# A change to a kernel

A Trainium2 kernel in raw Bass. Each change is traced through the code before it is run; then its result is given, and at the end why.

## The inputs

From the reference program:

~~~python
D_MODEL = 1024
BATCH = 1
SEQ = 512
DEPTH = 1
DEC_BATCH = 8
DEC_SEQ = 4
PAST_LEN = 4096
PAGE_SIZE = 128
SB_HEADS = 8
SB_HEAD_DIM = 64
SB_WIDTH = SB_HEADS * SB_HEAD_DIM
SB_Q_BLOCK = 128
SB_BIAS_INIT = -6.0
HG_HEADS = 8
HG_DK = 64
HG_DV = 64
HG_WIDTH_K = HG_HEADS * HG_DK
HG_WIDTH_V = HG_HEADS * HG_DV
HG_CHUNK = 32
N_GROUPS = 4
EXPERTS_PER_GROUP = 8
N_EXPERTS = N_GROUPS * EXPERTS_PER_GROUP
TOP_K = 2
D_FF_EXPERT = 512
MOE_BLOCK = 64
RMS_EPS = 1e-6
D_IN = 3 * SB_WIDTH + 2 * HG_WIDTH_K + 2 * HG_WIDTH_V + 2 * D_MODEL
kernel_name = "hybrid_stickbreak_hgrn2_hmoe_step"
_drawn_inputs = setup_inputs
def setup_inputs(seed: int = 0) -> dict:
    key = jax.random.key(seed)
    ks = jax.random.split(key, 24)
    f32 = jnp.float32
    n_pages = PAST_LEN // PAGE_SIZE
    n_used = DEC_BATCH * n_pages
    n_pool = n_used + n_used // 4
    def nrm(k, shape, scale):
        return jax.random.normal(k, shape, f32) * scale
    return {
        "x_prompt": nrm(ks[0], (BATCH, SEQ, D_MODEL), 1.0),
        "x_sample": nrm(ks[1], (DEC_BATCH, DEC_SEQ, D_MODEL), 1.0),
        "cache_k": nrm(ks[2], (DEPTH, n_pool, PAGE_SIZE, SB_HEADS, SB_HEAD_DIM), 1.0),
        "cache_v": nrm(ks[3], (DEPTH, n_pool, PAGE_SIZE, SB_HEADS, SB_HEAD_DIM), 1.0),
        "page_table": jax.random.permutation(ks[4], n_pool)[:n_used].reshape(DEC_BATCH, n_pages).astype(jnp.int32),
        "state_hgrn": nrm(ks[5], (DEPTH, DEC_BATCH, HG_HEADS, HG_DK, HG_DV), 0.5),
        "norm1_w": 1.0 + nrm(ks[6], (DEPTH, D_MODEL), 0.01),
        "w_in": nrm(ks[7], (DEPTH, D_MODEL, D_IN), D_MODEL ** -0.5),
        "q_norm_w": 1.0 + nrm(ks[8], (DEPTH, SB_HEAD_DIM), 0.01),
        "k_norm_w": 1.0 + nrm(ks[9], (DEPTH, SB_HEAD_DIM), 0.01),
        "sb_bias": SB_BIAS_INIT + nrm(ks[23], (DEPTH, SB_HEADS), 0.1),
        "lb_logits": nrm(ks[10], (DEPTH + 1, HG_WIDTH_K), 0.1),
        "hg_norm_w": 1.0 + nrm(ks[11], (DEPTH, HG_DV), 0.01),
        "w_branch_a": nrm(ks[12], (DEPTH, SB_WIDTH, D_MODEL), SB_WIDTH ** -0.5),
        "w_branch_b": nrm(ks[13], (DEPTH, HG_WIDTH_V, D_MODEL), HG_WIDTH_V ** -0.5),
        "w_out": nrm(ks[14], (DEPTH, D_MODEL, D_MODEL), D_MODEL ** -0.5),
        "norm2_w": 1.0 + nrm(ks[15], (DEPTH, D_MODEL), 0.01),
        "w_group_router": nrm(ks[16], (DEPTH, D_MODEL, N_GROUPS), D_MODEL ** -0.5),
        "b_group_router": nrm(ks[17], (DEPTH, N_GROUPS), 0.01),
        "w_expert_router": nrm(ks[18], (DEPTH, D_MODEL, N_EXPERTS), D_MODEL ** -0.5),
        "b_expert_router": nrm(ks[19], (DEPTH, N_EXPERTS), 0.01),
        "w_gate_exp": nrm(ks[20], (DEPTH, N_EXPERTS, D_MODEL, D_FF_EXPERT), D_MODEL ** -0.5),
        "w_up_exp": nrm(ks[21], (DEPTH, N_EXPERTS, D_MODEL, D_FF_EXPERT), D_MODEL ** -0.5),
        "w_down_exp": nrm(ks[22], (DEPTH, N_EXPERTS, D_FF_EXPERT, D_MODEL), D_FF_EXPERT ** -0.5),
    }
def setup_inputs(seed=0):
    import zlib
    import numpy as np
    out = dict(_drawn_inputs(seed))
    spreads = {}
    factors = {'norm1_w': 2.885,
     'q_norm_w': 8.0,
     'k_norm_w': 5.229,
     'sb_bias': 13.775,
     'hg_norm_w': 7.348,
     'norm2_w': 3.977,
     'b_group_router': 41.04,
     'b_expert_router': 3.963}
    for name, (base, spread) in spreads.items():
        noise = np.random.default_rng([zlib.crc32(name.encode()), seed]).standard_normal(out[name].shape)
        drawn = base * np.exp(spread * noise) if base else spread * noise
        out[name] = jnp.asarray(drawn.astype(out[name].dtype))
    for name, factor in factors.items():
        out[name] = (out[name] * factor).astype(out[name].dtype)
    return out
~~~

## The kernel

This version passes the check below. Parts that the changes do not touch are left out, as marked.

~~~python
from contextlib import ExitStack
import concourse.bass as bass
from concourse import mybir
F32 = mybir.dt.float32
I32 = mybir.dt.int32
U32 = mybir.dt.uint32
ALU = mybir.AluOpType
ACT = mybir.ActivationFunctionType
P = 128
D = 1024
KD = D // P
SEQ = 512
NB = 8
TQ = 4
TS = NB * TQ
T = SEQ + TS
TH = T // 2
NT = 5
ROWS = [P] * 4 + [TS]
H = 8
DH = 64
# ... lines 22 to 32 left out
NE = 32
NG = 4
EG = NE // NG
FF = 512
FJ = FF // P
BLK = 64
KMAX = T // BLK
NOVF = 2 * T // BLK
NBLK = NE + NOVF
SCALE = float(DH) ** -0.5
# ... lines 43 to 48 stand in the diff
    return isinstance(b, int) and b == 0
class Chain:
    def __init__(self, eng, sem):
        self.eng, self.sem, self.n, self.base = eng, sem, 0, 0
    def __call__(self, ins):
        ins.then_inc(self.sem, 1)
        self.n += 1
    def wait(self):
        self.eng.wait_ge(self.sem, self.base + self.n)
def hybrid_step(nc, a):
    ctx = ExitStack()
    with ctx:
# ... lines 61 to 63 left out
        def S(name):
            if name not in signals:
                signals[name] = ctx.enter_context(nc.semaphore(name))
            return signals[name]
        ps = ctx.enter_context(nc.psum_tensor("ps", [P, 8, 512], F32))
        xg_dram = nc.dram_tensor("expert_rows", [NBLK * BLK, D], F32).ap()
        yg_dram = nc.dram_tensor("expert_outs", [NBLK * BLK, D], F32).ap()
        ident = sb("ident", [P, P])
        ones = sb("ones", [P, P])
        tri_ge = sb("tri_ge", [P, P])
        headones = sb("headones", [P, P])
        mask_lt = sb("mask_lt", [P, P])
# ... lines 76 to 88 left out
        eps = sb("eps", [P, 1])
        ss = sb("ss", [P, 8])
        rstd = sb("rstd", [P, 8])
        ss2 = sb("ss2", [P, 8])
        rstd2 = sb("rstd2", [P, 8])
# ... lines 94 to 96 left out
        h2 = mixers[:, 0:NT * D].rearrange("p (a b) -> p a b", a=NT)
        ARENA = 42240
        arena = sb("arena", [P, ARENA])
        def carve(off, *dims):
            n = 1
            for d in dims:
                n *= d
            assert off + n <= ARENA, (off, dims)
            v = arena[:, off:off + n]
            if len(dims) == 2:
                v = v.rearrange("p (a b) -> p a b", a=dims[0])
            if len(dims) == 3:
                v = v.rearrange("p (a b c) -> p a b c", a=dims[0], b=dims[1])
            return v
        def flat(v):
            return v.rearrange("p a b -> p (a b)")
# ... lines 113 to 160 left out
        mrg = carve(4096, KD, T)
        m_sa = carve(9092, 2, T)
        m_sb = carve(10180, 2, T)
        wab = [carve(0, CT, D), carve(28672, CT, D)]
        x2 = carve(32768, NT, D)
        gw = [[carve(19200 + 4096 * i + 2048 * e, KD, 256) for e in range(2)] for i in range(2)]
        WO_PARTS = [(12288, 6), (37888, 2)]
        wo = [arena[:, o + D * k:o + D * k + D] for o, n in WO_PARTS for k in range(n)]
# ... lines 169 to 176 stand in the diff
        m_hr = carve(M0 + 4096, 2, FF)
        m_h = carve(M0 + 5120, 2, FJ, BLK)
        m_y = carve(M0 + 5632, 2, D)
        wgv = [carve(0, KD, FF), carve(12288, KD, FF)]
# ... lines 181 to 187 stand in the diff
        x_tok = [a["x_prompt"][0, P * i:P * i + P, :] for i in range(4)] + [
            a["x_sample"].rearrange("b q d -> (b q) d")]
        w_in = a["w_in"][0].rearrange("(p k) n -> p k n", k=KD)
        w_br = [a[n][0].rearrange("(c p) n -> p c n", p=P) for n in ("w_branch_a", "w_branch_b")]
        CHUNKS = [("cols", qT), ("cols", kT), ("rows", vtok), ("cols", hqT), ("rows", ftok), ("rows", itok),
                  ("cols", gT)]
        JOBS = [(c, j) for c, (kind, _) in enumerate(CHUNKS) for j in range(4 if kind == "cols" else NT)]
        CHUNK_END = [max(n for n, (c, _) in enumerate(JOBS) if c == cc) + 1 for cc in range(len(CHUNKS))]
# ... lines 196 to 200 left out
        def each(v, n):
            return v.rearrange("p (a b) -> p a b", a=n)
        def diag3(off):
            return each(arena[:, off:off + 1536], 3)[:, :, 0:P]
        ps_attn = ps[:, 0:3, :].rearrange("p b c -> p (b c)")[:, 0:AZ]
        ps_h2 = ps[:, 4:6, :].rearrange("p b (k m) -> p (b k) m", k=4)
        kout_flat = kout.rearrange("p a b -> p (a b)")
        a_z_off, a_L_off = A0, A0 + 8960
        taken = [0]
# ... lines 210 to 225 stand in the diff
        block = ctx.enter_context(nc.Block())
        @block.sync
        def _(sp):
# ... lines 229 to 231 left out
            for c in range(len(CHUNKS)):
# ... lines 233 to 235 left out
                if c == 5:
# ... lines 237 to 239 left out
                    sp.dma_start(a["new_v_sample"][0].rearrange("b q h d -> (b q) (h d)"),
                                 vtok[0:TS, 4, :]).then_inc(S("rows_stored"), 16)
# ... lines 242 to 244 left out
                    sp.dma_start(a["new_k_sample"][0].rearrange("b q h d -> (b q) (h d)"),
                                 kout[0:TS, 4, :]).then_inc(S("rows_stored"), 16)
            def pages_of(n):
# ... lines 248 to 250 left out
                _, values = nc.values_load_multi_w_load_instructions(
# ... lines 252 to 294 left out
            for i in range(NT):
                sp.dma_start(x2[0:ROWS[i], i, :], x_tok[i]).then_inc(S("x_again"), 16)
# ... lines 297 to 299 left out
            for o, n in WO_PARTS:
                sp.dma_start(each(arena[:, o:o + D * n], n), w_out[:, k:k + n]).then_inc(S("w_out"), 16)
# ... lines 302 to 318 left out
            def down_weights(n):
                u = n % 2
                if n >= 2:
# ... lines 322 to 328 stand in the diff
            sp.wait_ge(S("h2_scattered"), 32 * NT)
            sp.wait_ge(S("logits"), NT)
            for n in range(NE):
# ... lines 332 to 338 left out
            novf = sp.value_load(tab[0:1, NOVF:NOVF + 1], min_val=0, max_val=NOVF)
            with sp.Fori(0, NOVF) as i:
                e = sp.value_load(tab[0:1, bass.ds(i, 1)], min_val=0, max_val=NE - 1)
# ... lines 342 to 353 left out
            for i in range(NT):
                sp.wait_ge(S("y_rows"), i + 1)
                dst = a["y_prompt"][0, P * i:P * i + P, :] if i < 4 else a["y_sample"].rearrange("b q d -> (b q) d")
                sp.dma_start(dst, x2[0:ROWS[i], i, :]).then_inc(S("rows_stored"), 16)
# ... lines 358 to 360 left out
        def _(pool):
# ... lines 362 to 370 left out
            chain.wait()
# ... lines 372 to 386 left out
            chain.wait()
# ... lines 388 to 396 left out
            chain.wait()
# ... lines 398 to 400 left out
            pool.dma_start(xg_dram[0:full * P, :].rearrange("(n p) d -> p n d", p=P),
                           flat(ybT)[:, 0:D].unsqueeze(1).to_broadcast([P, full, D])).then_inc(S("rows_zeroed"), 16)
# ... lines 403 to 405 left out
            pool.dma_start(extra, flat(ybT)[0:BLK, 0:D].unsqueeze(1).to_broadcast([BLK, NOVF, D])
                           ).then_inc(S("rows_zeroed"), 16)
            pool.wait_ge(S("attn_values"), H)
            nc.gpsimd.memset(flat(state[:, 0]), 0.0).then_inc(S("states_zero"), 1)
# ... lines 410 to 423 left out
            pool.wait_ge(S("x2"), 1)
            chain(nc.gpsimd.iota(gcol_i, pattern=[[1, NG], [0, EG]], base=0, channel_multiplier=0))
            chain(nc.gpsimd.iota(ecol_i, pattern=[[1, NE]], base=0, channel_multiplier=0))
            chain.wait()
            nc.gpsimd.tensor_copy(gcol, gcol_i).then_inc(S("counters"), 1)
# ... lines 429 to 435 stand in the diff
                            ap=slot_i[0:ROWS[i], 2 * i + k:2 * i + k + 1].bitcast(U32), axis=0),
                        in_=h2[0:ROWS[i], i, :], in_offset=None).then_inc(S("h2_scattered"), 16)
            pool.wait_ge(S("extra_table"), 1)
            novf = pool.value_load(tab[0:1, NOVF:NOVF + 1], min_val=0, max_val=NOVF)
# ... lines 440 to 443 left out
            for i in range(NT):
                for k in range(2):
                    pool.indirect_dma_start(
                        out=yg[0:ROWS[i], 2 * i + k, :], out_offset=None, in_=yg_dram,
                        in_offset=bass.IndirectOffsetOnAxis(
                            ap=slot_i[0:ROWS[i], 2 * i + k:2 * i + k + 1].bitcast(U32), axis=0)
                    ).then_inc(S(f"y_gathered_{i}"), 16)
        @block.tensor
        def _(pe):
            mm = nc.tensor.matmul
            turn = nc.tensor.transpose
            pe.wait_ge(S("constants"), 1)
            for i, r in enumerate(ROWS):
                pe.wait_ge(S("x_normed"), i + 1)
                for kk in range(2):
# ... lines 459 to 461 left out
                    for c in range(4):
                        cols = xt[0:r, i, :].rearrange("p (m k) -> p k m", k=KD)[:, 4 * kk + c, :]
# ... lines 464 to 551 left out
            def new_scores():
                pe.wait_ge(S("q_blocks"), 1)
                pe.wait_ge(S("projection_out"), len(JOBS))
                for c in range(CT):
                    own = qblk_of(0, 0, c)
                    own = bass.AP(own.tensor, own.offset,
# ... lines 558 to 560 left out
            def new_sums():
# ... lines 562 to 564 left out
                for sg in range(NSET):
                    for c in range(CT):
                        own = n_L[0:TS, 64 * c + 32 * sg:64 * c + 32 * sg + 32]
# ... lines 568 to 692 left out
            def hgrn(k):
# ... lines 694 to 726 left out
                elif k < 21:
                    if k == 18:
                        out_of_scores(4, 0, 0)
                        out_of_scores(4, 1, CT * TS).then_inc(S("hg_out"), 1)
# ... lines 731 to 734 left out
            def branch_product(m, e):
# ... lines 736 to 740 left out
                for k in range(KD if e < 2 else CT):
                    for hf in range(2):
                        cols = slice(TH * hf, TH * hf + TH)
# ... lines 744 to 781 left out
            pe.wait_ge(S("decoded"), NSET)
            for m in range(KD):
                for e in range(0 if m else 2, 4):
# ... lines 785 to 833 stand in the diff
            mm(ps[:, 5, NE + 1:NE + 2], ones[0:NE, :], r_ov[0:NE, 0:1], start=True, stop=True
               ).then_inc(S("list_sums"), 1)
            pe.wait_ge(S("extra_after"), 1)
            mm(ps[:, 4, 0:NOVF], ones[0:NE, :], r_ind[0:NE, :], start=True, stop=True).then_inc(S("list_sums"), 1)
            def rows_to_cols(n):
# ... lines 839 to 842 left out
                for k in range(KD):
                    cols = xg[0:BLK, u, :].rearrange("p (m k) -> p k m", k=KD)[:, k, :]
                    last = turn(ps[:, 0, BLK * k:BLK * k + BLK], cols, ident[0:BLK, 0:BLK])
                last.then_inc(S("rows_turned"), 1)
            def gate_up(n):
# ... lines 848 to 854 left out
                for k in range(KD):
                    mm(ps[0:BLK, 1 + u, :], xgT[:, u, k, :], wgv[u][:, k, :], start=k == 0, stop=k == KD - 1)
                    last = mm(ps[BLK:P, 1 + u, :], xgT[:, u, k, :], wuv[u][:, k, :], start=k == 0, stop=k == KD - 1)
                last.then_inc(S("gate_up"), 1)
            def turn_hidden(n):
                u = n % 2
                pe.wait_ge(S("hidden"), n + 1)
                cols = m_hr[0:BLK, u, :].rearrange("p (m j) -> p j m", j=FJ)
# ... lines 863 to 887 left out
            with pe.Fori(0, NOVF) as i:
                with pe.If(i < novf):
                    pe.wait_ge(S("extra_loaded"), (i + 1) * 64)
                    pe.sem_inc(S("pe_passed"), 1)
                    for k in range(KD):
                        cols = xg[0:BLK, 0, :].rearrange("p (m k) -> p k m", k=KD)[:, k, :]
# ... lines 894 to 902 left out
                    cols = m_hr[0:BLK, 0, :].rearrange("p (m j) -> p j m", j=FJ)
# ... lines 904 to 916 left out
        def _(act):
            fn = nc.scalar.activation
            def load(dst, src, signal):
                act.dma_start(dst, src).then_inc(S(signal), 16)
# ... lines 921 to 933 left out
            def projection_out(n):
# ... lines 935 to 940 left out
                else:
                    r = ROWS[j]
                    func, scale = (ACT.Exp, -1.0) if dst is ftok else (ACT.Copy, 1.0)
                    fn(dst[0:r, j, :], ps[0:r, bank, :], func, scale=scale).then_inc(S("projection_out"), 1)
            def head_roots(m):
                for c in range(CT):
# ... lines 947 to 949 left out
                    fn(each(rs[m][:, c, :], 2), ps[:, 2 * (c % 2):2 * (c % 2) + 2, 0:TH], ACT.Sqrt,
                       scale=1.0 / DH, bias=eps[:, :]).then_inc(S("head_roots"), 1)
# ... lines 952 to 1005 left out
            def hgrn(k):
# ... lines 1007 to 1015 left out
                elif k >= 21:
# ... lines 1017 to 1021 left out
                    fn(rs[2][:, c, :], rs[2][:, c, :], ACT.Exp, scale=-0.5).then_inc(S("head_roots"), 1)
                    if c == 0:
                        act.wait_ge(S("ib"), NB)
                        fn(flat(gs), flat(gT), ACT.Exp, scale=-1.0).then_inc(S("g_parts"), 1)
                    elif c < 3:
                        act.wait_ge(S("g_parts"), c)
                        if c == 1:
                            fn(flat(gs), flat(gs), ACT.Ln, bias=1.0).then_inc(S("g_parts"), 1)
                        else:
                            fn(flat(gs), flat(gs), ACT.Exp, scale=-1.0).then_inc(S("g_parts"), 1)
            def keys_out(n):
                for j in (0, 2):
# ... lines 1034 to 1036 left out
                    fn(d_kt[:, n % 2, :, P * j:P * j + P], each(ps[:, TURN, :], CT), ACT.Copy).then_inc(S("kT_act"), 1)
            def softplus_parts(m):
# ... lines 1039 to 1043 left out
                fn(d_z, ps[:, ZB, :], ACT.Identity, scale=SCALE, bias=d_c[:, 0:1]).then_inc(S("set_softplus"), 1)
# ... lines 1045 to 1049 left out
                fn(d_e, d_e, ACT.Exp, scale=-1.0).then_inc(S("set_softplus"), 1)
# ... lines 1051 to 1053 left out
                fn(d_ln, d_e, ACT.Ln, bias=1.0).then_inc(S("set_softplus"), 1)
            def set_weights(m):
                act.wait_ge(S("set_sums"), 2 * m + 2)
                fn(d_e, d_z, ACT.Exp).then_inc(S("set_weights"), 1)
            def weights_out(m):
# ... lines 1059 to 1061 left out
                fn(flat(d_at[:, m % 2]), ps[:, WB, :], ACT.Copy).then_inc(S("weights_out"), 1)
# ... lines 1063 to 1081 left out
            for m in range(KD):
                for e, dst in enumerate((m_sa, m_sb)):
                    act.wait_ge(S("branch_products"), 4 * m + e + 1)
                    if m >= 2:
                        act.wait_ge(S("merged"), m - 1)
                    fn(each(dst[:, m % 2, :], 2), ps[:, 2 * e:2 * e + 2, 0:TH], ACT.Sigmoid).then_inc(S("gates_read"), 1)
# ... lines 1088 to 1118 stand in the diff
                if n >= 2:
                    act.wait_ge(S("hidden"), n - 1)
                fn(m_s[0:BLK, u, :], ps[0:BLK, 1 + u, :], ACT.Silu).then_inc(S("silu"), 1)
            def y_out(n):
# ... lines 1123 to 1126 left out
                fn(m_y[:, u, 0:512], ps[:, 5 + u, :], ACT.Copy).then_inc(S("y_act"), 1)
                act.wait_ge(S("y_act"), n + 1)
                for hf in range(2):
                    act.dma_start(yg_dram[n * BLK:n * BLK + BLK, 512 * hf:512 * hf + 512],
                                  m_y[BLK * hf:BLK * hf + BLK, u, 0:512]).then_inc(S(f"out_stored_{u}"), 16)
# ... lines 1132 to 1139 left out
            novf = act.value_load(tab[0:1, NOVF:NOVF + 1], min_val=0, max_val=NOVF)
            with act.Fori(0, NOVF) as i:
                with act.If(i < novf):
# ... lines 1143 to 1146 left out
                    fn(m_y[0:BLK, 0, 0:512], ps[0:BLK, 5, :], ACT.Copy).then_inc(S("extra_act"), 1)
# ... lines 1148 to 1154 left out
        def _(dve):
            v = nc.vector
            chain = Chain(dve, S("vector_chain"))
            stt = v.scalar_tensor_tensor
# ... lines 1159 to 1167 left out
            for i, r in enumerate(ROWS):
                dve.wait_ge(S("row_roots"), i + 1)
                chain(v.reciprocal(rstd[0:r, i:i + 1], rstd[0:r, i:i + 1]))
                chain.wait()
# ... lines 1172 to 1179 left out
            def head_squares(m, xT):
                if m:
                    dve.wait_ge(S("head_sums"), 4 * m)
                v.tensor_tensor(flat(sq[m]), flat(xT), flat(xT), ALU.mult).then_inc(S("squares"), 1)
            def head_scaled(m, xT, c):
                dve.wait_ge(S("head_roots"), 4 * m + c + 1)
                chain(v.reciprocal(rs[m][:, c, :], rs[m][:, c, :]))
                chain.wait()
# ... lines 1188 to 1317 left out
            def sample_states(b):
                g = each(g_e[:, 0:CT * TS], CT)[:, :, TQ * b + TQ - 1:TQ * b + 2 * TQ:TQ].rearrange("p c b -> p b c")
                dve.wait_ge(S("sample_kv"), b + 2)
                own = state0[:, b:b + 2]
                chain(v.tensor_tensor(own, own, g.unsqueeze(3).to_broadcast([P, 2, CT, 64]), ALU.mult))
                chain.wait()
                own = own.rearrange("p b c k -> p (b c k)")
# ... lines 1325 to 1347 left out
            def hgrn(k):
# ... lines 1349 to 1376 left out
                else:
# ... lines 1378 to 1384 left out
                    elif c == 3:
                        chain.wait()
                        dve.wait_ge(S("heads_normed"), 3 * CT)
                        v.tensor_tensor(flat(ybT), flat(ybT), flat(gs), ALU.mult).then_inc(S("yb"), 1)
            def keys_out(n):
                for j in (1, 3):
# ... lines 1391 to 1393 left out
                    v.tensor_copy(d_kt[:, n % 2, :, P * j:P * j + P], each(ps[:, TURN + 1, :], CT)).then_inc(S("kT_dve"), 1)
            def losses(m):
# ... lines 1396 to 1401 left out
                chain.wait()
                start = d_c[:, 3:4] if m % NGRP else d_c[:, 1 + m // NGRP:2 + m // NGRP]
                v.tensor_tensor_scan(out=d_R[:, ::-1], data0=d_t[:, ::-1], data1=d_ln[:, ::-1], initial=start,
                                     op0=ALU.add, op1=ALU.add).then_inc(S("set_sums"), 1)
                dve.wait_ge(S("set_sums"), 2 * m + 1)
                v.tensor_tensor(d_z, d_z, d_R, ALU.subtract).then_inc(S("set_sums"), 1)
# ... lines 1408 to 1410 left out
            def decoded(sg):
                dve.wait_ge(S("values_turned"), sg + 1)
                for s in range(PER_SET):
                    b = PER_SET * sg + s
                    for e in range(2):
                        hs = slice(64 * e, 64 * e + 64)
                        own = 8 * s + 4 * e
# ... lines 1418 to 1444 left out
            for m in range(KD):
                dve.wait_ge(S("branch_products"), 4 * m + 3)
                dve.wait_ge(S("gates_read"), 2 * m + 2)
                v.tensor_tensor(each(mrg[:, m, :], 2), each(m_sa[:, m % 2, :], 2), ps[:, 4:6, 0:TH], ALU.mult
                                ).then_inc(S("branches_read"), 1)
                dve.wait_ge(S("branch_products"), 4 * m + 4)
                v.tensor_tensor(each(m_sb[:, m % 2, :], 2), each(m_sb[:, m % 2, :], 2), ps[:, 6:8, 0:TH], ALU.mult
                                ).then_inc(S("branches_read"), 1)
# ... lines 1453 to 1559 stand in the diff
                if n >= 2:
                    dve.wait_ge(S("gate_up"), n - 1)
                v.tensor_copy(flat(xgT[:, u]), ps[:, 0, :]).then_inc(S("xg_cols"), 1)
# ... lines 1563 to 1569 left out
            def hidden_cols(n):
# ... lines 1571 to 1574 left out
                v.tensor_copy(flat(m_h[:, u]), ps[:, 7, FJ * BLK * u:FJ * BLK * u + FJ * BLK]).then_inc(S("hidden_cols"), 1)
# ... lines 1576 to 1583 left out
            with dve.Fori(0, NOVF) as i:
                with dve.If(i < novf):
                    dve.wait_ge(S("extra_products"), extra_stage(i, 1))
                    v.tensor_copy(flat(xgT[:, 0]), ps[:, 0, :]).then_inc(S("extra_dve"), 1)
# ... lines 1588 to 1590 left out
                    v.tensor_copy(flat(m_h[:, 0]), ps[:, 7, 0:FJ * BLK]).then_inc(S("extra_dve"), 1)
                    dve.wait_ge(S("extra_products"), extra_stage(i, 4))
                    dve.wait_ge(S("extra_stored"), i * 16 + 16)
                    v.tensor_copy(m_y[0:BLK, 0, 512:D], ps[0:BLK, 6, :]).then_inc(S("extra_dve"), 1)
# ... lines 1595 to 1597 left out
            for i, r in enumerate(ROWS):
# ... lines 1599 to 1601 left out
                stt(out=x2[0:r, i, :], in0=yg[0:r, 2 * i + 1, :], scalar=wts[0:r, 2 * i + 1:2 * i + 2], in1=x2[0:r, i, :],
                    op0=ALU.mult, op1=ALU.add).then_inc(S("y_rows"), 1)
# ... lines 1604 to 1627 left out
~~~

## The check

Each version is built for the chip and then run in the instruction-level simulator with its race detector on. The run must end, and the outputs must be finite and agree with the reference within bounds. A version can fail by a data race, a semaphore race, a deadlock, NaN or inf, wrong values, a read of memory that it has not written, or a refusal by the build. The simulator fills memory that was never written with NaN and refuses most reads of bytes that still belong to an earlier tile. The race detector takes semaphore waits and drains, with what follows from them, as order. Queue order serves between TensorE's matmuls and transposes, except in the row-tile case below; on another engine it does not order a compute instruction's write after an earlier compute instruction's read, whatever the distance. It also counts as data races, when nothing orders them, two engines on one PSUM bank and 32-partition quadrant, reads included; two matmuls from different row tiles of one tiling mode into one bank and quadrant; and two Pool instructions in which different Q7 cores both read or both write the same 16 partitions, the cores being counted from each operand's start partition. A wait on an engine's compute instruction covers its earlier compute instructions. Most reads of SBUF or PSUM bytes last written under another tensor's name are refused, padding included.

## Change 1, to the kernel above

~~~diff
--- before.py
+++ after.py
@@ -43,6 +43,7 @@
 EPS = 1e-6
 BIG = 1e30
 AZ = 1280
+ORDER = [4, 0, 1, 2, 3]
 SB_OFF = [0, 512, 1024, 896]
 SB_LEN = [512, 384, 256, 128]
 def first(b):
@@ -169,8 +170,8 @@
         M0 = 24576
         h2T = carve(M0, 2, KD, P)
         w2r = carve(M0 + 2048, D)
-        wr = carve(M0 + 3072, KD, 36)
-        sqj = carve(M0 + 3360, D)
+        wr = carve(M0 + 3072, KD, 40)
+        sqj = carve(M0 + 3392, D)
         xg = carve(M0, 2, D)
         xgT = carve(M0 + 2048, 2, KD, BLK)
         m_s = carve(M0 + 3072, 2, FF)
@@ -181,7 +182,8 @@
         wuv = [carve(4096, KD, FF), carve(16384, KD, FF)]
         wdv = [carve(8192, FJ, D), carve(20480, FJ, D)]
         yg = carve(0, 2 * NT, D)
-        route = carve(39936, 1536)
+        ROUTE = 2304
+        route = carve(39936, ROUTE)
         tab = sb("tab", [P, 32], I32)
         slot_i = sb("slot_i", [P, 2 * NT], I32)
         wts = sb("wts", [P, 2 * NT])
@@ -210,16 +212,20 @@
         def small(n):
             o = taken[0]
             taken[0] += n
-            assert taken[0] <= 1536
+            assert taken[0] <= ROUTE
             return route[:, o:o + n]
         gcol_i, ecol_i = small(NE).bitcast(I32), small(NE).bitcast(I32)
-        gcol, ecol, r_b36, r_lg = small(NE), small(NE), small(NG + NE), small(NG + NE)
-        r_gl, r_gm, r_gi, r_em, r_ei = small(8), small(8), small(8).bitcast(U32), small(8), small(8).bitcast(U32)
-        r_ng, r_gf, r_ge, r_gs, r_e2, r_gap, r_t1 = (small(k) for k in (1, 1, NG, 1, 1, 1, 1))
-        r_m, r_n, r_el, r_j = small(NE), small(NE), small(NE), small(NE)
-        r_O = small(NE * NT)
-        r_Ok = small(2 * NT * NE).rearrange("p (a b) -> p a b", a=2 * NT)
-        r_rank, r_ov, r_cnt, r_base, r_ind, r_incl = (small(k) for k in (NE * NT, P, P, NE, NOVF, 1))
+        gcol, ecol, r_low, r_tops = small(NE), small(NE), small(NE), small(KMAX)
+        w2c, r_b = small(KD), small(40)
+        r_lg = small(NT * 40).rearrange("p (a b) -> p a b", a=NT)
+        r_gm, r_em = (small(8 * NT).rearrange("p (a b) -> p a b", a=NT) for _ in range(2))
+        r_gi, r_ei = (small(8 * NT).bitcast(U32).rearrange("p (a b) -> p a b", a=NT) for _ in range(2))
+        r_gf, r_ng, r_gap, r_e2, r_gs, r_t1 = (small(NT) for _ in range(6))
+        r_ge = small(NG * NT)
+        r_n, r_el = small(NE), small(NE)
+        r_O, r_S = small(NE * NT), small(NE * NT)
+        r_Ok, r_j = (small(2 * NT * NE).rearrange("p (a b) -> p a b", a=2 * NT) for _ in range(2))
+        r_rank, r_ov, r_cnt, r_more, r_base, r_ind, r_incl = (small(k) for k in (NE * NT, P, 1, KMAX, NE, NOVF, 1))
         r_EI, r_RK, r_BK = small(2 * NT), small(2 * NT), small(2 * NT)
         def extra_stage(i, k):
             return 4 * i + 4 + k
@@ -322,7 +328,7 @@
                     sp.wait_ge(S("down"), n - 1)
                 sp.dma_start(wdv[u], a["w_down_exp"][0, n].rearrange("(p j) d -> p j d", j=FJ)
                              ).then_inc(S(f"w_down_exp_{u}"), 16)
-            sp.wait_ge(S("mixed"), NT)
+            sp.wait_ge(S("mixed"), 2 * NT)
             for n in range(2):
                 gate_up_weights(n)
                 down_weights(n)
@@ -429,7 +435,7 @@
             nc.gpsimd.tensor_copy(ecol, ecol_i).then_inc(S("counters"), 1)
             pool.wait_ge(S("rows_zeroed"), 48)
             pool.wait_ge(S("slots"), 1)
-            for i in range(NT):
+            for i in ORDER:
                 for k in range(2):
                     pool.indirect_dma_start(
                         out=xg_dram, out_offset=bass.IndirectOffsetOnAxis(
@@ -785,49 +791,72 @@
                     branch_product(m, e)
             pe.wait_ge(S("merged"), KD)
             pe.wait_ge(S("w_out"), 16 * len(WO_PARTS))
-            def mix(i):
+            def mix_samples():
+                for k in range(KD):
+                    for j in range(4):
+                        last = mm(ps[32 * j:32 * j + 32, 0, 0:256], mrg[:, k, SEQ:T], wo[k][:, 256 * j:256 * j + 256],
+                                  start=k == 0, stop=k == KD - 1)
+                last.then_inc(S("mixed"), 2)
+            def mix(p, hf, ks):
+                i = ORDER[p]
+                for k in ks:
+                    last = mm(ps[:, 2 * (p % 2) + hf, :], mrg[:, k, P * i:P * i + P], wo[k][:, 512 * hf:512 * hf + 512],
+                              start=k == 0, stop=k == KD - 1)
+                    if k == KD - 1:
+                        last.then_inc(S("mixed"), 1)
+            def turn_x2(p):
+                i = ORDER[p]
                 r = ROWS[i]
-                if i >= 2:
-                    pe.wait_ge(S("x2"), i - 1)
+                pe.wait_ge(S("x2"), 2 * p + 2)
+                if p:
+                    pe.wait_ge(S("x2_cols"), p)
+                    pe.wait_ge(S("x2_cols_act"), p)
                 for k in range(KD):
-                    for hf in range(2):
-                        last = mm(ps[0:r, 2 * (i % 2) + hf, :], mrg[:, k, P * i:P * i + r], wo[k][:, 512 * hf:512 * hf + 512],
-                                  start=k == 0, stop=k == KD - 1)
-                last.then_inc(S("mixed"), 1)
-            def turn_h2(i):
+                    cols = x2[0:r, i, :].rearrange("p (m k) -> p k m", k=KD)[:, k, :]
+                    last = turn(ps[:, 4 + k // 4, P * (k % 4):P * (k % 4) + r], cols, ident[0:r, 0:r])
+                last.then_inc(S("x2_turned"), 1)
+            def router(p):
+                r = ROWS[ORDER[p]]
+                pe.wait_ge(S("x2_cols"), p + 1)
+                pe.wait_ge(S("x2_cols_act"), p + 1)
+                if p == 0:
+                    pe.wait_ge(S("router_weights"), 1)
+                if p >= 2:
+                    pe.wait_ge(S("logits_read"), p - 1)
+                for k in range(KD):
+                    last = mm(ps[0:r, 6, 64 * (p % 2):64 * (p % 2) + 40], h2T[:, p % 2, k, 0:r], wr[:, k, :],
+                              start=k == 0, stop=k == KD - 1)
+                last.then_inc(S("logits"), 1)
+            def listed(p):
+                return r_O[:, NE * ORDER[0]:NE * ORDER[0] + NE] if p == 1 else r_S[:, NE * p:NE * p + NE]
+            def ranks(p):
+                i = ORDER[p]
                 r = ROWS[i]
-                pe.wait_ge(S("h2"), i + 1)
-                if i:
-                    pe.wait_ge(S("h2_cols"), i)
-                for k in range(KD):
-                    cols = h2[0:r, i, :].rearrange("p (m k) -> p k m", k=KD)[:, k, :]
-                    last = turn(ps[:, 4 + k // 4, P * (k % 4):P * (k % 4) + r], cols, ident[0:r, 0:r])
-                last.then_inc(S("h2_turned"), 1)
-            def router(i):
-                r = ROWS[i]
-                pe.wait_ge(S("h2_cols"), i + 1)
-                if i:
-                    pe.wait_ge(S("logits_read"), i)
-                for k in range(KD):
-                    last = mm(ps[0:r, 6, 0:NG + NE], h2T[:, i % 2, k, 0:r], wr[:, k, :], start=k == 0, stop=k == KD - 1)
-                last.then_inc(S("logits"), 1)
-            for i in range(NT + 2):
-                if i < NT:
-                    mix(i)
-                if i == 2:
-                    pe.wait_ge(S("router_inputs"), 80)
-                if i >= 2:
-                    router(i - 2)
-                if 1 <= i <= NT:
-                    turn_h2(i - 1)
-            pe.wait_ge(S("chosen"), NT)
-            for i, r in enumerate(ROWS):
-                for j in range(i + 1):
-                    lhs = mask_lt[0:r, 0:r] if j == i else ones[0:ROWS[j], 0:r]
-                    mm(ps[0:r, 7, NE * i:NE * i + NE], lhs, r_O[0:ROWS[j], NE * j:NE * j + NE], start=j == 0, stop=j == i)
-            for j, r in enumerate(ROWS):
-                last = mm(ps[0:NE, 6, 0:P], r_O[0:r, NE * j:NE * j + NE], ones[0:r, :], start=j == 0, stop=j == NT - 1)
-            last.then_inc(S("list_sums"), 1)
+                pe.wait_ge(S("chosen"), p + 1)
+                last = mm(ps[0:r, 7, NE * i:NE * i + NE], mask_lt[0:r, 0:r], r_O[0:r, NE * i:NE * i + NE],
+                          start=True, stop=p == 0)
+                if p:
+                    last = mm(ps[0:r, 7, NE * i:NE * i + NE], ones[:, 0:r], listed(p), start=False, stop=True)
+                return last
+            mix_samples()
+            for p in range(1, NT):
+                if p >= 2:
+                    pe.wait_ge(S("x2"), 2 * p - 3)
+                mix(p, 0, range(4))
+                turn_x2(p - 1)
+                mix(p, 0, range(4, KD))
+                router(p - 1)
+                if p >= 2:
+                    pe.wait_ge(S("x2"), 2 * p - 2)
+                    ranks(p - 2)
+                mix(p, 1, range(KD))
+            turn_x2(NT - 1)
+            ranks(NT - 2)
+            router(NT - 1)
+            ranks(NT - 1)
+            last = r_O[:, NE * ORDER[-1]:NE * ORDER[-1] + NE]
+            mm(ps[0:NE, 7, 256:257], last, ones[:, 0:1], start=True, stop=False)
+            mm(ps[0:NE, 7, 256:257], listed(NT - 1), ones[:, 0:1], start=False, stop=True).then_inc(S("list_sums"), 1)
             pe.wait_ge(S("extra_blocks"), 1)
             mm(ps[:, 5, 0:NE], r_ov[0:NE, :], mask_lt[0:NE, 0:NE], start=True, stop=True)
             mm(ps[0:NE, 5, NE:NE + 1], tri_le[0:NE, 0:NE], r_ov[0:NE, 0:1], start=True, stop=True)
@@ -1088,31 +1117,35 @@
             act.wait_ge(S("branch_products"), 4 * KD)
             load(w2r[:, :], a["norm2_w"].to_broadcast([P, D]), "router_inputs")
             act.wait_ge(S("merged"), KD)
+            act.wait_ge(S("route_zero"), 1)
+            load(w2c, a["norm2_w"][0].rearrange("(p k) -> p k", k=KD), "router_inputs")
             load(wr[:, :, 0:NG], a["w_group_router"][0].rearrange("(p k) n -> p k n", k=KD), "router_inputs")
-            load(wr[:, :, NG:NG + NE], a["w_expert_router"][0].rearrange("(p k) n -> p k n", k=KD), "router_inputs")
-            act.wait_ge(S("route_zero"), 1)
-            load(r_b36[:, 0:NG], a["b_group_router"].to_broadcast([P, NG]), "router_inputs")
-            load(r_b36[:, NG:NG + NE], a["b_expert_router"].to_broadcast([P, NE]), "router_inputs")
-            def norm2(i):
+            load(wr[:, :, 8:8 + NE], a["w_expert_router"][0].rearrange("(p k) n -> p k n", k=KD), "router_inputs")
+            load(r_b[:, 0:NG], a["b_group_router"].to_broadcast([P, NG]), "router_inputs")
+            load(r_b[:, 8:8 + NE], a["b_expert_router"].to_broadcast([P, NE]), "router_inputs")
+            nc.scalar.preload_act_table_set("natural_log_exp_and_others")
+            def row_scale(p):
+                i = ORDER[p]
                 r = ROWS[i]
-                act.wait_ge(S("x2"), i + 1)
-                if i:
-                    act.wait_ge(S("row_squares"), NT + i)
+                act.wait_ge(S("x2"), 2 * p + 2)
+                if p:
+                    act.wait_ge(S("row_squares"), NT + p)
                 fn(sqj[0:r, :], x2[0:r, i, :], ACT.Square, accum_out=ss2[0:r, i:i + 1]).then_inc(S("row_squares"), 1)
-                act.wait_ge(S("row_inverses"), 1 + i)
-                fn(rstd2[0:r, i:i + 1], rstd2[0:r, i:i + 1], ACT.Sqrt).then_inc(S("row_scales"), 1)
-            def router_exps(i):
-                r = ROWS[i]
-                act.wait_ge(S("group_max"), i + 1)
-                fn(r_ge[0:r, :], r_gl[0:r, 0:NG], ACT.Exp, bias=r_ng[0:r, :], accum_out=r_gs[0:r, :]
-                   ).then_inc(S("group_sum"), 1)
-                act.wait_ge(S("expert_gap"), i + 1)
-                fn(r_e2[0:r, :], r_gap[0:r, :], ACT.Exp).then_inc(S("expert_ratio"), 1)
-            for i in range(NT + 2):
-                if i < NT:
-                    norm2(i)
-                if i >= 2:
-                    router_exps(i - 2)
+                act.wait_ge(S("x2_turned"), p + 1)
+                if p >= 2:
+                    act.wait_ge(S("logits"), p - 1)
+                fn(h2T[:, p % 2, 4:8, 0:r], each(ps[:, 5, :], 4)[:, :, 0:r], ACT.Copy).then_inc(S("x2_cols_act"), 1)
+                act.wait_ge(S("row_squares"), NT + p + 1)
+                fn(rstd2[0:r, i:i + 1], ss2[0:r, i:i + 1], ACT.Ln, scale=1.0 / D, bias=eps[0:r, :]).then_inc(S("row_logs"), 1)
+                act.wait_ge(S("row_logs"), p + 1)
+                fn(rstd2[0:r, i:i + 1], rstd2[0:r, i:i + 1], ACT.Exp, scale=-0.5).then_inc(S("row_scales"), 1)
+            for p in range(NT):
+                row_scale(p)
+            act.wait_ge(S("gaps"), NT)
+            for i, r in enumerate(ROWS):
+                fn(r_ge[0:r, NG * i:NG * i + NG], r_lg[0:r, i, 0:NG], ACT.Exp, bias=r_ng[0:r, i:i + 1],
+                   accum_out=r_gs[0:r, i:i + 1]).then_inc(S("group_sum"), 1)
+            fn(r_e2, r_gap, ACT.Exp).then_inc(S("expert_ratio"), 1)
             def silu(n):
                 u = n % 2
                 act.wait_ge(S("gate_up"), n + 1)
@@ -1453,107 +1486,117 @@
                 dve.wait_ge(S("branches_read"), 2 * m + 2)
                 v.tensor_tensor(mrg[:, m, :], mrg[:, m, :], m_sb[:, m % 2, :], ALU.add).then_inc(S("merged"), 1)
             dve.wait_ge(S("merged"), KD)
-            v.memset(route, 0.0).then_inc(S("route_zero"), 1)
-            dve.wait_ge(S("x_again"), 16 * NT)
-            def norm2(i):
+            chain(v.memset(route, 0.0))
+            chain(v.memset(flat(wr), 0.0))
+            chain.wait()
+            chain(v.memset(r_low, -BIG))
+            v.memset(r_b[:, NG:8], -BIG).then_inc(S("route_zero"), 1)
+            def step(ins):
+                chain(ins)
+                chain.wait()
+            def added(p, hf):
+                dve.wait_ge(S("mixed"), 2 * p + hf + 1)
+                own = x2[:, ORDER[p], 512 * hf:512 * hf + 512]
+                v.tensor_tensor(own, own, ps[:, 2 * (p % 2) + hf, :], ALU.add).then_inc(S("x2"), 1)
+            def samples_added():
+                dve.wait_ge(S("mixed"), 2)
+                for j in range(4):
+                    own = x2[0:TS, 4, 256 * j:256 * j + 256]
+                    last = v.tensor_tensor(own, own, ps[32 * j:32 * j + 32, 0, 0:256], ALU.add)
+                last.then_inc(S("x2"), 2)
+            def x2_cols(p):
+                r = ROWS[ORDER[p]]
+                dve.wait_ge(S("x2_turned"), p + 1)
+                if p >= 2:
+                    dve.wait_ge(S("logits"), p - 1)
+                v.tensor_copy(h2T[:, p % 2, 0:4, 0:r], each(ps[:, 4, :], 4)[:, :, 0:r]).then_inc(S("x2_cols"), 1)
+            def normed(p):
+                i = ORDER[p]
                 r = ROWS[i]
-                dve.wait_ge(S("mixed"), i + 1)
-                v.tensor_tensor(each(x2[0:r, i, :], 2), each(x2[0:r, i, :], 2), ps[0:r, 2 * (i % 2):2 * (i % 2) + 2, :],
-                                ALU.add).then_inc(S("x2"), 1)
-                dve.wait_ge(S("row_squares"), NT + i + 1)
-                chain(v.tensor_scalar(rstd2[0:r, i:i + 1], ss2[0:r, i:i + 1], 1.0 / D, EPS, ALU.mult, ALU.add))
-                chain.wait()
-                v.reciprocal(rstd2[0:r, i:i + 1], rstd2[0:r, i:i + 1]).then_inc(S("row_inverses"), 1)
-                dve.wait_ge(S("row_scales"), 1 + i)
-                dve.wait_ge(S("router_inputs"), 80)
-                dve.wait_ge(S("x2"), i + 1)
+                dve.wait_ge(S("row_scales"), p + 1)
                 stt(out=h2[0:r, i, :], in0=x2[0:r, i, :], scalar=rstd2[0:r, i:i + 1], in1=w2r[0:r, :],
                     op0=ALU.mult, op1=ALU.mult).then_inc(S("h2"), 1)
-            def step(ins):
-                chain(ins)
-                chain.wait()
-            def h2_cols(i):
+            def choose(p):
+                i = ORDER[p]
                 r = ROWS[i]
-                dve.wait_ge(S("h2_turned"), i + 1)
-                if i >= 2:
-                    dve.wait_ge(S("logits"), i - 1)
-                v.tensor_copy(h2T[:, i % 2, :, 0:r], ps_h2[:, :, 0:r]).then_inc(S("h2_cols"), 1)
-            def choose(i):
-                r = ROWS[i]
-                dve.wait_ge(S("logits"), i + 1)
-                g, x = slice(0, r), slice(NG, NG + NE)
-                v.tensor_tensor(r_lg[g, :], ps[g, 6, 0:NG + NE], r_b36[g, :], ALU.add).then_inc(S("logits_read"), 1)
-                dve.wait_ge(S("logits_read"), i + 1)
-                chain(v.memset(r_gl[g, NG:8], -BIG))
-                step(v.tensor_copy(r_gl[g, 0:NG], r_lg[g, 0:NG]))
-                step(v.max(r_gm[g, :], r_gl[g, :]))
-                chain(v.max_index(r_gi[g, :], r_gm[g, :], r_gl[g, :]))
-                v.tensor_scalar(r_ng[g, :], r_gm[g, 0:1], -1.0, None, ALU.mult).then_inc(S("group_max"), 1)
-                chain.wait()
-                step(v.tensor_copy(r_gf[g, :], r_gi[g, 0:1]))
-                step(v.tensor_scalar(r_m[g, :], gcol[g, :], r_gf[g, :], None, ALU.is_equal))
-                chain(v.tensor_scalar(r_n[g, :], r_m[g, :], BIG, -BIG, ALU.mult, ALU.add))
-                step(v.tensor_tensor(r_el[g, :], r_lg[g, x], r_m[g, :], ALU.mult))
-                step(v.tensor_tensor(r_el[g, :], r_el[g, :], r_n[g, :], ALU.add))
-                step(v.max(r_em[g, :], r_el[g, :]))
-                chain(v.max_index(r_ei[g, :], r_em[g, :], r_el[g, :]))
-                v.tensor_tensor(r_gap[g, :], r_em[g, 1:2], r_em[g, 0:1], ALU.subtract).then_inc(S("expert_gap"), 1)
-                chain.wait()
-                step(v.tensor_copy(r_EI[g, 2 * i:2 * i + 2], r_ei[g, 0:2]))
+                g = slice(0, r)
+                x = r_lg[g, i, 8:8 + NE]
+                dve.wait_ge(S("logits"), p + 1)
+                dve.wait_ge(S("row_scales"), p + 1)
+                stt(out=r_lg[g, i, :], in0=ps[g, 6, 64 * (p % 2):64 * (p % 2) + 40], scalar=rstd2[g, i:i + 1], in1=r_b[g, :],
+                    op0=ALU.mult, op1=ALU.add).then_inc(S("logits_read"), 1)
+                dve.wait_ge(S("logits_read"), p + 1)
+                step(v.max(r_gm[g, i, :], r_lg[g, i, 0:8]))
+                step(v.max_index(r_gi[g, i, :], r_gm[g, i, :], r_lg[g, i, 0:8]))
+                step(v.tensor_copy(r_gf[g, i:i + 1], r_gi[g, i, 0:1]))
+                step(stt(out=r_n[g, :], in0=gcol[g, :], scalar=r_gf[g, i:i + 1], in1=r_low[g, :],
+                         op0=ALU.not_equal, op1=ALU.mult))
+                step(v.tensor_tensor(r_el[g, :], r_n[g, :], x, ALU.add))
+                step(v.max(r_em[g, i, :], r_el[g, :]))
+                step(v.max_index(r_ei[g, i, :], r_em[g, i, :], r_el[g, :]))
+                step(v.tensor_copy(r_EI[g, 2 * i:2 * i + 2], r_ei[g, i, 0:2]))
                 for k in range(2):
                     chain(v.tensor_scalar(r_Ok[g, 2 * i + k, :], ecol[g, :], r_EI[g, 2 * i + k:2 * i + k + 1], None, ALU.is_equal))
                 chain.wait()
                 v.tensor_tensor(r_O[g, NE * i:NE * i + NE], r_Ok[g, 2 * i, :], r_Ok[g, 2 * i + 1, :], ALU.add
                                 ).then_inc(S("chosen"), 1)
-                dve.wait_ge(S("group_sum"), i + 1)
-                dve.wait_ge(S("expert_ratio"), i + 1)
-                step(v.tensor_scalar(r_t1[g, :], r_e2[g, :], 1.0, None, ALU.add))
-                step(v.tensor_tensor(r_t1[g, :], r_t1[g, :], r_gs[g, :], ALU.mult))
-                step(v.reciprocal(wts[g, 2 * i:2 * i + 1], r_t1[g, :]))
-                step(v.tensor_tensor(wts[g, 2 * i + 1:2 * i + 2], wts[g, 2 * i:2 * i + 1], r_e2[g, :], ALU.mult))
-            for i in range(NT + 2):
-                if i < NT:
-                    norm2(i)
-                if 1 <= i <= NT:
-                    h2_cols(i - 1)
-                if i == 2:
-                    dve.wait_ge(S("router_inputs"), 80)
-                    dve.wait_ge(S("counters"), 2)
-                if i >= 2:
-                    choose(i - 2)
+                if 0 < p < NT - 1:
+                    dve.wait_ge(S("chosen"), p + 1)
+                    before = r_O[:, NE * ORDER[0]:NE * ORDER[0] + NE] if p == 1 else r_S[:, NE * p:NE * p + NE]
+                    step(v.tensor_tensor(r_S[:, NE * p + NE:NE * p + 2 * NE], before, r_O[:, NE * i:NE * i + NE], ALU.add))
+                chain(v.tensor_scalar(r_ng[g, i:i + 1], r_gm[g, i, 0:1], -1.0, None, ALU.mult))
+                v.tensor_tensor(r_gap[g, i:i + 1], r_em[g, i, 1:2], r_em[g, i, 0:1], ALU.subtract).then_inc(S("gaps"), 1)
+            dve.wait_ge(S("x_again"), 16 * NT)
+            samples_added()
+            dve.wait_ge(S("router_inputs"), 96)
+            v.tensor_tensor(wr, wr, w2c.unsqueeze(2).to_broadcast([P, KD, 40]), ALU.mult).then_inc(S("router_weights"), 1)
+            dve.wait_ge(S("counters"), 2)
+            chain(v.tensor_scalar(r_tops, ecol[:, 0:KMAX], float(BLK), float(BLK), ALU.mult, ALU.add))
+            for p in range(1, NT):
+                x2_cols(p - 1)
+                added(p, 0)
+                normed(p - 1)
+                choose(p - 1)
+                added(p, 1)
+            x2_cols(NT - 1)
+            choose(NT - 1)
+            normed(NT - 1)
             dve.wait_ge(S("list_sums"), 1)
-            step(v.tensor_copy(r_cnt[0:NE, :], ps[0:NE, 6, 0:P]))
-            step(v.tensor_scalar(r_ov[0:NE, :], r_cnt[0:NE, :], float(BLK), None, ALU.is_gt))
-            for k in range(2, KMAX + 1):
-                add = stt(out=r_ov[0:NE, :], in0=r_cnt[0:NE, :], scalar=float(BLK * k), in1=r_ov[0:NE, :],
-                          op0=ALU.is_gt, op1=ALU.add)
-                if k < KMAX:
-                    step(add)
-            add.then_inc(S("extra_blocks"), 1)
+            step(v.tensor_copy(r_cnt[0:NE, :], ps[0:NE, 7, 256:257]))
+            step(v.tensor_tensor(r_more[0:NE, :], r_tops[0:NE, :], r_cnt[0:NE, :].to_broadcast([NE, KMAX]), ALU.is_lt))
+            step(v.tensor_reduce(r_incl[0:NE, :], r_more[0:NE, :], mybir.AxisListType.X, ALU.add))
+            v.tensor_copy(r_ov[0:NE, :], r_incl[0:NE, :].to_broadcast([NE, P])).then_inc(S("extra_blocks"), 1)
             chain(v.tensor_copy(r_rank[:, 0:NE * 4], ps[:, 7, 0:NE * 4]))
-            chain(v.tensor_copy(r_rank[0:TS, NE * 4:NE * 5], ps[0:TS, 7, NE * 4:NE * 5]))
+            step(v.tensor_copy(r_rank[0:TS, NE * 4:NE * 5], ps[0:TS, 7, NE * 4:NE * 5]))
+            pairs = r_Ok.rearrange("p (a b) n -> p a b n", b=2)
+            sums = r_j.rearrange("p (a b) n -> p a b n", b=2)
+            step(v.tensor_tensor(sums, pairs, each(r_rank, NT).unsqueeze(2).to_broadcast([P, NT, 2, NE]), ALU.mult))
+            step(v.tensor_reduce(r_RK, r_j, mybir.AxisListType.X, ALU.add))
             dve.wait_ge(S("list_sums"), 2)
-            chain(v.tensor_copy(r_base[:, :], ps[:, 5, 0:NE]))
-            chain(v.tensor_copy(r_incl[0:NE, :], ps[0:NE, 5, NE:NE + 1]))
-            chain(v.tensor_copy(tab[0:1, NOVF:NOVF + 1], ps[0:1, 5, NE + 1:NE + 2]))
-            chain.wait()
-            v.tensor_scalar(r_ind[0:NE, :], ecol[0:NE, 0:NOVF], r_incl[0:NE, :], None, ALU.is_ge).then_inc(S("extra_after"), 1)
-            for i, r in enumerate(ROWS):
-                for k in range(2):
-                    col = slice(2 * i + k, 2 * i + k + 1)
-                    step(v.tensor_tensor_reduce(r_j[0:r, :], r_Ok[0:r, 2 * i + k, :], r_rank[0:r, NE * i:NE * i + NE], 1.0, 0.0,
-                                                ALU.mult, ALU.add, r_RK[0:r, col]))
-                    step(v.tensor_tensor_reduce(r_j[0:r, :], r_Ok[0:r, 2 * i + k, :], r_base[0:r, :], 1.0, 0.0,
-                                                ALU.mult, ALU.add, r_BK[0:r, col]))
+            step(v.tensor_copy(r_base[:, :], ps[:, 5, 0:NE]))
+            step(v.tensor_tensor(r_j, r_Ok, r_base.unsqueeze(1).to_broadcast([P, 2 * NT, NE]), ALU.mult))
+            step(v.tensor_reduce(r_BK, r_j, mybir.AxisListType.X, ALU.add))
             step(v.tensor_tensor(r_BK, r_BK, r_EI, ALU.subtract))
             step(v.tensor_scalar(r_BK, r_BK, float(BLK), float((NE - 1) * BLK), ALU.mult, ALU.add))
             step(stt(out=r_BK, in0=r_RK, scalar=float(BLK), in1=r_BK, op0=ALU.is_ge, op1=ALU.mult))
             step(v.tensor_tensor(r_RK, r_RK, r_BK, ALU.add))
             step(stt(out=r_RK, in0=r_EI, scalar=float(BLK), in1=r_RK, op0=ALU.mult, op1=ALU.add))
             v.tensor_copy(slot_i[:, :], r_RK).then_inc(S("slots"), 1)
+            chain(v.tensor_copy(r_incl[0:NE, :], ps[0:NE, 5, NE:NE + 1]))
+            chain(v.tensor_copy(tab[0:1, NOVF:NOVF + 1], ps[0:1, 5, NE + 1:NE + 2]))
+            chain.wait()
+            v.tensor_scalar(r_ind[0:NE, :], ecol[0:NE, 0:NOVF], r_incl[0:NE, :], None, ALU.is_ge).then_inc(S("extra_after"), 1)
             dve.wait_ge(S("list_sums"), 3)
             step(v.tensor_scalar(r_ov[0:1, 0:NOVF], ps[0:1, 4, 0:NOVF], float(NE - 1), None, ALU.min))
             v.tensor_copy(tab[0:1, 0:NOVF], r_ov[0:1, 0:NOVF]).then_inc(S("extra_table"), 1)
+            dve.wait_ge(S("group_sum"), NT)
+            dve.wait_ge(S("expert_ratio"), 1)
+            by_choice = wts[:, :].rearrange("p (a b) -> p b a", b=2)
+            step(v.tensor_scalar(r_t1, r_e2, 1.0, None, ALU.add))
+            step(v.tensor_tensor(r_t1, r_t1, r_gs, ALU.mult))
+            step(v.reciprocal(r_t1, r_t1))
+            chain(v.tensor_copy(by_choice[:, 0, :], r_t1))
+            step(v.tensor_tensor(by_choice[:, 1, :], r_t1, r_e2, ALU.mult))
             def cols_out(n):
                 u = n % 2
                 dve.wait_ge(S("rows_turned"), n + 1)
~~~

### Trace

1. The hunks in order.
   - `ORDER` added.
   - `wr` widened to 40 columns; `sqj` moved by 32.
   - `route` grows to 2304; the router scratch is laid out per block, `[.., NT]`.
   - SP waits for `mixed` at 2*NT.
   - Pool scatters in `ORDER`.
   - PE: `mix_samples` in bank 0, `mix` in banks 0 to 3, transposes of `x2` in banks 4 and 5, logits in bank 6, ranks and counts in bank 7.
   - ACT: six router loads, half of the column copies, Ln and Exp for the row scale, and the softmax exponentials at the end.
   - DVE: the matching adds, `choose`, running sums `r_S`, batched slot arithmetic, and batched weights into `wts`.

2. Space. `small` takes 64 + 96 + 8 = 168, then 48 (216), 200 (416), 80 (496), 80 (576), 30 (606), 20 (626), 64 (690), 320 (1010), 640 (1650), 347 (1997) and 30 (2027). This is under 2304, and 39936 + 2304 = 42240 = `ARENA`. `wr` is 27648 to 27968 and `sqj` 27968 to 28992. The latter crosses `wab[1]` at 28672, but ACT waits for `merged` at KD, which follows all branch products. Earlier users of the grown tail of `route` are in left-out lines.

3. `mixed` and `x2` counts. `mix_samples` adds 2, then each of 8 halves adds 1, total 10 = 2*NT. `added(1, 0)` waits for 3 and `added(4, 1)` for 10. `x2` goes to 2 after the samples, 3 and 4 for p=1, and 10 at the end. `mix(2, 0)` rewrites bank 0 after `x2 >= 1`, reachable only by the samples' increment. `mix(3, 0)` waits for 3 (bank 2 read), and `mix(4, 1)` for 6 (bank 1 read). The reuse is guarded.

4. Do the interleaved groups in `mix_samples` clear each other? Output partitions 0, 32, 64 and 96 are different quadrants, and the Trainium skill's PSUM page makes `first_mm` act per bank and quadrant. They are independent. DVE reads `ps[32 * j:...]` against `x2[0:TS]`, one PSUM and one SBUF input, so the rule on two SBUF inputs is not touched.

5. Can `router(1)` write bank 6 while DVE reads logits 0 there? It has no `logits_read` wait at p=1. `turn_x2(1)` before it waits for `x2 >= 4`, the increment of `added(1, 1)`, which DVE issues after `choose(0)`. A wait on that instruction covers the earlier read. At p=4, `turn_x2(4)` waits for 10, after `choose(3)`. Bank 6 stays safe.

6. Banks 4 and 5. `turn_x2(p)` waits for both copy semaphores at p, and each reader waits for `x2_turned`. `h2T[:, p % 2]` is rewritten at p=2 after `logits >= 1`. Both halves are awaited by `router`.

7. Ranks. `chosen >= p + 1` also covers `r_S`, since its slice for p is written in `choose(p - 1)`. For p=1 `listed` reads 128 rows of block 4's `r_O`; rows 32 to 127 are zero from `v.memset(route, 0.0)`. p=2 uses O4+O0; p=4 uses slice 128:160. Each rank group finishes before another start in bank 7. The final count sums block 3 and `r_S` slice 4, all five blocks.

8. Progress. PE p=1 needs `x2 >= 2` and `router_weights`. DVE gives both after the 96 of `router_inputs` (six loads of 16). DVE then needs `x2_turned` 1, `mixed` 3, `logits` 1 and `mixed` 4, issued by PE without a further DVE wait inside that trip. The last trip ends with `x2` at 10, then `turn_x2(4)`, `ranks(3)` on `chosen >= 4`, and `router(4)`. No cycle.

9. Router values. `w2c` is folded into `wr` in the same `(p k)` layout as the transposes. Columns 4 to 7 have weight 0 and bias -1e30. `r_low` times not_equal gives 0 or -1e30. `r_tops` is 64 to 512, so the overflow count equals the removed loop's. Everything is finite here.

10. Slot arithmetic. `r_j` is rewritten only after a chained reduce. `r_incl` is reused after `list_sums >= 2`, which depends on `extra_blocks`, issued by its reader. DVE's bank 5 reads precede `extra_after`, which PE awaits. SP, Pool and PE waits keep their totals.

11. Final weights use all partitions: `step(v.tensor_scalar(r_t1, r_e2, 1.0, None, ALU.add))`, then times `r_gs`, then `v.reciprocal(r_t1, r_t1)`. Who wrote rows 32 to 127 of column 4? ACT writes `accum_out=r_gs[0:r, i:i + 1]` with r = 32 for i=4, so those rows of `r_gs` hold the memset's 0. `r_gap` is 0 there too, and `fn(r_e2, r_gap, ACT.Exp)` over 128 rows gives 1. So `r_t1` is (1 + 1) * 0 = 0 in 96 rows.

12. Is that zero replaced before the reciprocal? No write to rows 32 to 127 of `r_gs` column 4 is printed after the memset, and `choose` on block 4 uses `g = slice(0, 32)`. The reciprocal of 0 is inf. It is copied into `by_choice[:, 0, :]` and multiplied by `r_e2` = 1 into the other column. The removed code worked on `[g, :]` rows only and never met this zero.

13. Does it reach an output? The final update reads `wts[0:r, ...]`, 32 rows for block 4, so the stored values stay finite. The inf exists in `r_t1` and `wts` on every schedule. The failure class counts an inf on the way.

14. Weighing. Bank reuse, semaphore totals and ranks close on printed lines. The remaining definite defect is the inf in unused rows. It is deterministic, but harmless to the outputs, so a check of final tensors alone would let it through. The forecast is a stop for a non-finite value at the reciprocal of `r_t1`.

Verdict before the run: it produces NaN or inf (chance of passing: 37 in 100).

### Result

The version produced NaN or inf.

~~~text
NonfiniteError: arena has 96 nonfinite elements, 15%
~~~

## Trying a fix

Step 11 found it: the 96 elements are rows 32 to 127 of column 4, 15% of the 128 by 5 `r_t1`, carved from `arena`. A repair can supply a nonzero `r_gs` there; seeding it before `route_zero` keeps the batched arithmetic.

~~~diff
--- before.py
+++ after.py
@@ -1491,4 +1491,5 @@
             chain.wait()
             chain(v.memset(r_low, -BIG))
+            chain(v.memset(r_gs, 1.0))
             v.memset(r_b[:, NG:8], -BIG).then_inc(S("route_zero"), 1)
             def step(ins):
~~~

Unused rows now give (1 + 1) * 1 = 2, whose reciprocal is 0.5, so both columns of `wts` are finite. The seed follows the awaited clear of `route`, and ACT overwrites the used rows after `gaps`. The chain counts its own increment and no space is added. The remaining risk is a race or wrong value that the early stop hid in the later routing or expert code; the printed waits show none. Chance of passing: 80 in 100.

The patched version passed the check.

The run confirms that seeding `r_gs` removes the nonfinite value; the patched version was not run on a chip. The patch cures the fault for the check: the unused rows of `wts` now hold 0.5 and the used rows keep their values. It gives up no overlap and no part of the change, at the cost of one small memset. The printed lines show no other place to mend.

## Why change 1 failed

The deciding rule is the check's: a nonfinite value on the way can fail a version, even in rows that no output uses. The message names no reporting instruction. The old kernel did the same arithmetic on `[g, :]`, only the block's own rows. The printed update reads `wts[0:r, ...]`, so by the printed lines the inf rows reach no output.

On a chip. Only the checker objects to this; by the code and the pages no harm to the result on a chip follows (not run).

The trace in hindsight. The forecast was right, and steps 11 and 12 decided it, by the true cause.

Step 8 is false twice. "DVE gives both after the 96": `samples_added()` raises `x2` to 2 before `dve.wait_ge(S("router_inputs"), 96)`; only `router_weights` follows that wait. "issued by PE without a further DVE wait inside that trip": `router(0)` waits for `x2_cols` at 1, which DVE increments. Its finding of no cycle still holds, since that copy needs only `x2_turned`.

Step 10 says that "SP, Pool and PE waits keep their totals". Read literally, that is false of SP's wait on `mixed`, which goes from `NT` to `2 * NT`, as step 1 lists. The new total matches the total of 10 that step 3 counts.

The sum 2027 in step 2 recounts correctly. The doubts about bank reuse and progress are settled for the simulator by the patched version, which differs in one memset. Step 2 left earlier users of the `route` tail to unprinted lines.

To carry over. When per-block arithmetic on `[0:r]` rows is batched over all 128 partitions, work out what the short block's unused rows hold at each operation that can turn a finite value into inf or NaN, such as a reciprocal; a memset of zero does not keep them finite through a division by them.
